# Spreading the S5 kernel-table stores over several slots with a second staging buffer, and moving the weight preparation earlier in the GLU loop

A Trainium2 kernel in Tile, reviewed for correctness before it was run.

## The reference

~~~python
import math
import jax, jax.numpy as jnp
from jax import lax
import numpy as np
D_MODEL = 1024
BATCH = 1
SEQ = 256
DEPTH = 4
CTX_LEN = 256
GRID_W = 64
N_MIXERS = 3
MIXER_POOL = 0
MIXER_SSM = 1
MIXER_NAT = 2
N_POOL_LAYERS = (DEPTH + 2) // 3
N_SSM_LAYERS = (DEPTH + 1) // 3
N_NAT_LAYERS = DEPTH // 3
POOL_WINDOWS = (2, 4, 8, 16)
POOL_GROUP = D_MODEL // len(POOL_WINDOWS)
SSM_GROUP = 16
SSM_GROUPS = D_MODEL // SSM_GROUP
SSM_STATE = 64
SSM_DT_MIN = 1e-3
SSM_DT_MAX = 1e-1
SSM_MAX_REAL = -1e-4
NAT_HEADS = 16
NAT_HEAD_DIM = D_MODEL // NAT_HEADS
NAT_ROWS = 8
NAT_COLS = 16
D_FF = 2816
FFN_CONV = 3
RMS_EPS = 1e-6
NEG_INF = -1e30
kernel_name = "hybrid_pool_s5_natten_dit"
def _ctx_read_after(i):
    return any((j % N_MIXERS) != MIXER_POOL for j in range(i + 1, DEPTH))
def _rmsnorm(x, g):
    x32 = x.astype(jnp.float32)
    y = x32 * lax.rsqrt(jnp.mean(x32 * x32, axis=-1, keepdims=True) + RMS_EPS)
    return (y * g.astype(jnp.float32)).astype(x.dtype)
def _modulate(x, shift, scale):
    return x * (1 + scale) + shift
def _pool_mixer(u, w, b, scale):
    bsz, n, _ = u.shape
    ng = len(POOL_WINDOWS)
    u32 = u.astype(jnp.float32).reshape(bsz, n, ng, POOL_GROUP)
    csum = jnp.pad(jnp.cumsum(u32, axis=1), ((0, 0), (1, 0), (0, 0), (0, 0)))
    t = np.arange(n)
    parts = []
    for gi, win in enumerate(POOL_WINDOWS):
        lo = np.clip(t - win // 2, 0, n - 1)
        hi = np.clip(t + win - 1 - win // 2, 0, n - 1)
        cnt = (hi - lo + 1).astype(np.float32)[None, :, None]
        cs = csum[:, :, gi]
        mean = (jnp.take(cs, hi + 1, axis=1) - jnp.take(cs, lo, axis=1)) / cnt
        parts.append(mean - u32[:, :, gi])
    p = jnp.stack(parts, axis=2)
    y = jnp.einsum('blgc,gcd->blgd', p, w.astype(jnp.float32)) + b.astype(jnp.float32).reshape(ng, POOL_GROUP)
    return (y.reshape(bsz, n, D_MODEL) * scale.astype(jnp.float32)).astype(u.dtype)
def _s5_discretise(a_re, a_im, log_dt, b_re, b_im):
    lam = lax.complex(jnp.minimum(a_re.astype(jnp.float32), SSM_MAX_REAL), a_im.astype(jnp.float32))
    dt = jnp.exp(log_dt.astype(jnp.float32))[:, None]
    a_bar = jnp.exp(lam * dt)
    b_bar = ((a_bar - 1.0) / lam)[:, :, None] * lax.complex(b_re.astype(jnp.float32), b_im.astype(jnp.float32))
    return a_bar, b_bar
def _scan_op(e1, e2):
    a1, h1 = e1
    a2, h2 = e2
    return a1 * a2, a2 * h1 + h2
def _diag_scan(a_bar, bu, reverse):
    a = jnp.broadcast_to(a_bar, (1, bu.shape[1]) + a_bar.shape)
    _, h = lax.associative_scan(_scan_op, (a, bu), reverse=reverse, axis=1)
    return h
def _s5_mixer(u_lat, u_ctx, a_re, a_im, log_dt, b_re, b_im, c_re, c_im, d_skip, w1, b1, w2, b2, need_ctx_out):
    def grouped(u):
        return u.astype(jnp.float32).reshape(u.shape[0], u.shape[1], SSM_GROUPS, SSM_GROUP).astype(jnp.complex64)
    ul = grouped(u_lat)
    uc = grouped(u_ctx)
    y_lat = []
    y_ctx = []
    for direction in range(2):
        reverse = direction == 1
        a_bar, b_bar = _s5_discretise(a_re[direction], a_im[direction], log_dt[direction],
                                      b_re[direction], b_im[direction])
        c_cplx = lax.complex(c_re[direction].astype(jnp.float32), c_im[direction].astype(jnp.float32))
        h_ctx = _diag_scan(a_bar, jnp.einsum('blgc,gpc->blgp', uc, b_bar), reverse)
        h0 = h_ctx[:, 0] if reverse else h_ctx[:, -1]
        bu = jnp.einsum('blgc,gpc->blgp', ul, b_bar)
        entry = -1 if reverse else 0
        bu = bu.at[:, entry].add(a_bar * h0)
        h_lat = _diag_scan(a_bar, bu, reverse)
        y_lat.append(jnp.real(jnp.einsum('blgp,gcp->blgc', h_lat, c_cplx)))
        if need_ctx_out:
            y_ctx.append(jnp.real(jnp.einsum('blgp,gcp->blgc', h_ctx, c_cplx)))
    def glu_out(y, u):
        bsz, n, _ = u.shape
        y = y.reshape(bsz, n, D_MODEL) + d_skip.astype(jnp.float32) * u.astype(jnp.float32)
        g = jax.nn.gelu(y).astype(u.dtype)
        return ((g @ w1 + b1) * jax.nn.sigmoid(g @ w2 + b2)).astype(u.dtype)
    out_lat = glu_out(y_lat[0] + y_lat[1], u_lat)
    out_ctx = glu_out(y_ctx[0] + y_ctx[1], u_ctx) if need_ctx_out else None
    return out_lat, out_ctx
def _nat_mixer(u_lat, u_ctx, w_qkv, w_o, rpb, need_ctx_out):
    bsz, n, _ = u_lat.shape
    n_ctx = u_ctx.shape[1]
    rows = n // GRID_W
    kr = min(NAT_ROWS, rows)
    scale = NAT_HEAD_DIM ** -0.5
    qkv = (u_lat @ w_qkv).reshape(bsz, rows, GRID_W, 3, NAT_HEADS, NAT_HEAD_DIM)
    q = qkv[:, :, :, 0] * scale
    k = qkv[:, :, :, 1]
    v = qkv[:, :, :, 2]
    kvc = (u_ctx @ w_qkv[:, D_MODEL:]).reshape(bsz, n_ctx, 2, NAT_HEADS, NAT_HEAD_DIM)
    kc = kvc[:, :, 0]
    vc = kvc[:, :, 1]
    r = np.arange(rows)
    row_idx = np.clip(r - kr // 2, 0, rows - kr)[:, None] + np.arange(kr)[None, :]
    k_band = k[:, row_idx]
    v_band = v[:, row_idx]
    col = np.arange(GRID_W)
    col_start = np.clip(col - NAT_COLS // 2, 0, GRID_W - NAT_COLS)
    col_mask = (col[None, :] >= col_start[:, None]) & (col[None, :] < col_start[:, None] + NAT_COLS)
    row_off = row_idx - r[:, None] + (NAT_ROWS - 1)
    col_off = np.clip(col[None, :] - col[:, None], 1 - NAT_COLS, NAT_COLS - 1) + (NAT_COLS - 1)
    bias = rpb.astype(jnp.float32)[:, row_off][:, :, :, col_off]
    bias = jnp.transpose(bias, (1, 0, 3, 2, 4))
    s_loc = jnp.einsum('brihd,brjwhd->brhijw', q, k_band).astype(jnp.float32) + bias
    s_loc = jnp.where(col_mask[:, None, :], s_loc, NEG_INF)
    s_ctx = jnp.einsum('brihd,bchd->brhic', q, kc).astype(jnp.float32)
    n_loc = kr * GRID_W
    s = jnp.concatenate([s_loc.reshape(bsz, rows, NAT_HEADS, GRID_W, n_loc), s_ctx], axis=-1)
    p = jax.nn.softmax(s, axis=-1).astype(v.dtype)
    p_loc = p[..., :n_loc].reshape(bsz, rows, NAT_HEADS, GRID_W, kr, GRID_W)
    o = (jnp.einsum('brhijw,brjwhd->brihd', p_loc, v_band)
         + jnp.einsum('brhic,bchd->brihd', p[..., n_loc:], vc))
    out_lat = o.reshape(bsz, n, D_MODEL) @ w_o
    out_ctx = None
    if need_ctx_out:
        qc = (u_ctx @ w_qkv[:, :D_MODEL]).reshape(bsz, n_ctx, NAT_HEADS, NAT_HEAD_DIM) * scale
        sc = jnp.einsum('bqhd,bkhd->bhqk', qc, kc).astype(jnp.float32)
        pc = jax.nn.softmax(sc, axis=-1).astype(vc.dtype)
        oc = jnp.einsum('bhqk,bkhd->bqhd', pc, vc)
        out_ctx = oc.reshape(bsz, n_ctx, D_MODEL) @ w_o
    return out_lat, out_ctx
def _conv_ffn(u, w_up, conv_w, conv_b, w_down):
    hid = u @ w_up
    hid = lax.conv_general_dilated(hid, conv_w[:, None, :].astype(hid.dtype), window_strides=(1,),
                                   padding=((FFN_CONV // 2, FFN_CONV // 2),),
                                   dimension_numbers=('NWC', 'WIO', 'NWC'),
                                   feature_group_count=2 * D_FF) + conv_b
    val, gate = jnp.split(hid, 2, axis=-1)
    return (jax.nn.silu(gate) * val) @ w_down
def setup_inputs(seed: int = 0) -> dict:
    key = jax.random.key(seed)
    ks = iter(jax.random.split(key, 48))
    f32 = jnp.float32
    def nrm(shape, s):
        return jax.random.normal(next(ks), shape, f32) * s
    D = D_MODEL
    F2 = 2 * D_FF
    x = nrm((BATCH, SEQ, D), 1.0)
    c = nrm((BATCH, D), 1.0)
    ctx = nrm((BATCH, CTX_LEN, D), 1.0)
    c_ctx = nrm((D,), 1.0)
    norm1_g = 1.0 + nrm((DEPTH, D), 0.05)
    norm2_g = 1.0 + nrm((DEPTH, D), 0.05)
    ada_w = nrm((DEPTH, D, 6 * D), 0.5 * D ** -0.5)
    ada_b = nrm((DEPTH, 6 * D), 0.02)
    ffn_w_up = nrm((DEPTH, D, F2), D ** -0.5)
    ffn_conv_w = nrm((DEPTH, FFN_CONV, F2), FFN_CONV ** -0.5)
    ffn_conv_b = nrm((DEPTH, F2), 0.02)
    ffn_w_down = nrm((DEPTH, D_FF, D), D_FF ** -0.5)
    pool_w = nrm((N_POOL_LAYERS, len(POOL_WINDOWS), POOL_GROUP, POOL_GROUP), POOL_GROUP ** -0.5)
    pool_b = nrm((N_POOL_LAYERS, D), 0.02)
    pool_scale = 1.0 + nrm((N_POOL_LAYERS, D), 0.1)
    ssm_shape = (N_SSM_LAYERS, 2, SSM_GROUPS, SSM_STATE)
    s5_a_re = -0.5 * jnp.exp(nrm(ssm_shape, 0.05))
    s5_a_im = math.pi * jnp.arange(SSM_STATE, dtype=f32) + nrm(ssm_shape, 0.05)
    s5_log_dt = jax.random.uniform(next(ks), (N_SSM_LAYERS, 2, SSM_GROUPS), f32,
                                   math.log(SSM_DT_MIN), math.log(SSM_DT_MAX))
    s5_b_re = nrm((N_SSM_LAYERS, 2, SSM_GROUPS, SSM_STATE, SSM_GROUP), (2 * SSM_GROUP) ** -0.5)
    s5_b_im = nrm((N_SSM_LAYERS, 2, SSM_GROUPS, SSM_STATE, SSM_GROUP), (2 * SSM_GROUP) ** -0.5)
    s5_c_re = nrm((N_SSM_LAYERS, 2, SSM_GROUPS, SSM_GROUP, SSM_STATE), (2 * SSM_STATE) ** -0.5 * 4.0)
    s5_c_im = nrm((N_SSM_LAYERS, 2, SSM_GROUPS, SSM_GROUP, SSM_STATE), (2 * SSM_STATE) ** -0.5 * 4.0)
    s5_d = nrm((N_SSM_LAYERS, D), 1.0)
    s5_w1 = nrm((N_SSM_LAYERS, D, D), D ** -0.5)
    s5_b1 = nrm((N_SSM_LAYERS, D), 0.02)
    s5_w2 = nrm((N_SSM_LAYERS, D, D), D ** -0.5)
    s5_b2 = nrm((N_SSM_LAYERS, D), 0.02)
    nat_w_qkv = nrm((N_NAT_LAYERS, D, 3 * D), D ** -0.5)
    nat_w_o = nrm((N_NAT_LAYERS, D, D), D ** -0.5)
    nat_rpb = nrm((N_NAT_LAYERS, NAT_HEADS, 2 * NAT_ROWS - 1, 2 * NAT_COLS - 1), 0.02)
    final_g = 1.0 + nrm((D,), 0.05)
    return {"x": x, "c": c, "ctx": ctx, "c_ctx": c_ctx,
            "norm1_g": norm1_g, "norm2_g": norm2_g, "ada_w": ada_w, "ada_b": ada_b,
            "ffn_w_up": ffn_w_up, "ffn_conv_w": ffn_conv_w, "ffn_conv_b": ffn_conv_b, "ffn_w_down": ffn_w_down,
            "pool_w": pool_w, "pool_b": pool_b, "pool_scale": pool_scale,
            "s5_a_re": s5_a_re, "s5_a_im": s5_a_im, "s5_log_dt": s5_log_dt,
            "s5_b_re": s5_b_re, "s5_b_im": s5_b_im, "s5_c_re": s5_c_re, "s5_c_im": s5_c_im,
            "s5_d": s5_d, "s5_w1": s5_w1, "s5_b1": s5_b1, "s5_w2": s5_w2, "s5_b2": s5_b2,
            "nat_w_qkv": nat_w_qkv, "nat_w_o": nat_w_o, "nat_rpb": nat_rpb,
            "final_g": final_g}
def reference(x, c, ctx, c_ctx, norm1_g, norm2_g, ada_w, ada_b, ffn_w_up, ffn_conv_w, ffn_conv_b, ffn_w_down,
              pool_w, pool_b, pool_scale, s5_a_re, s5_a_im, s5_log_dt, s5_b_re, s5_b_im, s5_c_re, s5_c_im,
              s5_d, s5_w1, s5_b1, s5_w2, s5_b2, nat_w_qkv, nat_w_o, nat_rpb, final_g):
    h_lat = x
    h_ctx = ctx
    cond_lat = jax.nn.silu(c)
    cond_ctx = jax.nn.silu(c_ctx)
    for i in range(DEPTH):
        kind = i % N_MIXERS
        slot = i // N_MIXERS
        ctx_out = _ctx_read_after(i)
        ctx_in = ctx_out or kind != MIXER_POOL
        mod_lat = (cond_lat @ ada_w[i] + ada_b[i])[:, None, :]
        sh1, sc1, g1, sh2, sc2, g2 = jnp.split(mod_lat, 6, axis=-1)
        u_lat = _modulate(_rmsnorm(h_lat, norm1_g[i]), sh1, sc1)
        u_ctx = None
        if ctx_in:
            mod_ctx = cond_ctx @ ada_w[i] + ada_b[i]
            csh1, csc1, cg1, csh2, csc2, cg2 = jnp.split(mod_ctx, 6, axis=-1)
            u_ctx = _modulate(_rmsnorm(h_ctx, norm1_g[i]), csh1, csc1)
        if kind == MIXER_POOL:
            y_lat = _pool_mixer(u_lat, pool_w[slot], pool_b[slot], pool_scale[slot])
            y_ctx = _pool_mixer(u_ctx, pool_w[slot], pool_b[slot], pool_scale[slot]) if ctx_out else None
        elif kind == MIXER_SSM:
            y_lat, y_ctx = _s5_mixer(u_lat, u_ctx, s5_a_re[slot], s5_a_im[slot], s5_log_dt[slot],
                                     s5_b_re[slot], s5_b_im[slot], s5_c_re[slot], s5_c_im[slot],
                                     s5_d[slot], s5_w1[slot], s5_b1[slot], s5_w2[slot], s5_b2[slot], ctx_out)
        else:
            y_lat, y_ctx = _nat_mixer(u_lat, u_ctx, nat_w_qkv[slot], nat_w_o[slot], nat_rpb[slot], ctx_out)
        h_lat = h_lat + g1 * y_lat
        v_lat = _modulate(_rmsnorm(h_lat, norm2_g[i]), sh2, sc2)
        h_lat = h_lat + g2 * _conv_ffn(v_lat, ffn_w_up[i], ffn_conv_w[i], ffn_conv_b[i], ffn_w_down[i])
        if ctx_out:
            h_ctx = h_ctx + cg1 * y_ctx
            v_ctx = _modulate(_rmsnorm(h_ctx, norm2_g[i]), csh2, csc2)
            h_ctx = h_ctx + cg2 * _conv_ffn(v_ctx, ffn_w_up[i], ffn_conv_w[i], ffn_conv_b[i], ffn_w_down[i])
    return _rmsnorm(h_lat, final_g)
_drawn_inputs = setup_inputs
def setup_inputs(seed=0):
    import zlib
    import numpy as np
    out = dict(_drawn_inputs(seed))
    spreads = {}
    factors = {'norm1_g': 2.72,
     'ffn_conv_b': 5.203,
     'pool_b': 6.705,
     's5_a_re': 8.0,
     's5_b1': 8.0,
     's5_b2': 8.0,
     'nat_rpb': 8.0}
    for name, (base, spread) in spreads.items():
        noise = np.random.default_rng([zlib.crc32(name.encode()), seed]).standard_normal(out[name].shape)
        drawn = base * np.exp(spread * noise) if base else spread * noise
        out[name] = __import__('jax').numpy.asarray(drawn.astype(out[name].dtype))
    for name, factor in factors.items():
        out[name] = (out[name] * factor).astype(out[name].dtype)
    return out
~~~

## The kernel before

This version passed the check below.

Parts that the change does not touch are left out, as marked.

~~~python
from contextlib import ExitStack
from functools import partial
import numpy as np
import concourse.bass as bass
import concourse.tile as tile
from concourse import mybir
F32 = mybir.dt.float32
F32R = mybir.dt.float32r
BF16 = mybir.dt.bfloat16
I32 = mybir.dt.int32
AF = mybir.ActivationFunctionType
ALU = mybir.AluOpType
P = 128
D = 1024
KD = D // P
T = 256
DFF = 2816
NF = DFF // P
DEPTH = 4
EPS = 1e-6
WINS = (2, 4, 8, 16)
PW = P + max(WINS) // 2
HEADS = 16
HD = 64
PARTS = ((0, 6), (6, 12), (12, 17), (17, 22))
TOT = (0, 20, 22, 22)
LEAD = ((2, 2, 2, 0), (2, 2, 5, 0))
# ... lines 28 to 30 left out
GLU = ((0, 0), (1, 0), (0, 1), (1, 1), (2, 0), (2, 1), (3, 0), (3, 1))
# ... lines 32 to 34 left out
class Net:
# ... lines 36 to 51 left out
    def bank(self, name, shape=(P, 512), i=None):
        if i is None:
            i = self.n_bank = 1 - self.n_bank
        return self.psm.tile(list(shape), F32, tag=f"misc{i}", name=name)
    def add_bg(self, gen):
        self.bg.append(gen)
    def later(self, n, fn):
        self.due.append((self.now + n, fn))
    def run_due(self, all_=False):
# ... lines 61 to 91 left out
    def _dma(self):
# ... lines 93 to 97 left out
        t = self.wp.tile([P, 2048], F32, tag="raw", name=f"raw{j}", bufs=self.rb)
# ... lines 99 to 102 left out
    def w_tile(self, x, j):
        pool, j0, j1 = self.third
        if j0 <= j < j1 and (j - j0) % 3 == 0:
            return pool.tile([P, 2048], F32R, tag=f"w{x}", name=f"w{x}{j}")
        return self.wp.tile([P, 2048], F32R, tag=f"w{x}", name=f"w{x}{j}", bufs=self.wb)
# ... lines 108 to 151 left out
    def take(self):
# ... lines 153 to 156 left out
        return self.ready.pop(j)
    def ahead(self):
        more = self.wb if self.n_prep < self.third[2] else self.wb - 1
        while self.n_prep < min(self.limit, self.n_use + more):
            self._prep()
    def consts(self):
        nc, a, cp = self.nc, self.a, self.cp
        self.h = [cp.tile([P, 2 * T], F32, tag=f"h{d}", name=f"h{d}") for d in range(KD)]
        def load(name, shape):
            t = cp.tile(shape, F32, tag=name, name=name + "_sb")
# ... lines 167 to 175 left out
        self.sel = cp.tile([P, 4, P], F32, tag="sel", name="sel_sb")
        self.ones = cp.tile([P, 32], F32, tag="ones", name="ones")
        nc.gpsimd.memset(self.ones, 1.0)
        self.unit = cp.tile([P, 2, 32], F32, tag="unit", name="unit")
# ... lines 180 to 182 left out
        self.eps = cp.tile([P, 1], F32, tag="eps", name="eps")
        nc.gpsimd.memset(self.eps, EPS)
        self.eps_d = cp.tile([P, 1], F32, tag="eps_d", name="eps_d")
        nc.gpsimd.memset(self.eps_d, EPS * D / P)
        self.act(self.cT, self.cT, AF.Silu)
        self.mods = [cp.tile([P, 2, 48], F32, tag=f"mods{l}", name=f"mods{l}") for l in range(DEPTH)]
        self.gs = [cp.tile([P, 2, 2, KD], F32, tag=f"gs{l}", name=f"gs{l}") for l in range(DEPTH)]
# ... lines 190 to 197 left out
    def ada_load(self, l, b0, nb, i, tag="ada"):
        kk = 4 // nb
        pool, bufs = (self.up_, self.u_bufs) if tag == "u8" else (self.wp, {"ada": 2, "raw": self.rb}.get(tag, self.wb))
        w = pool.tile([P, kk, nb * 512], F32, tag=tag, name=f"ada{l}_{b0}_{i}", bufs=bufs)
# ... lines 202 to 211 left out
    def ada_turn(self, l, b0, nb, ps, bank=1):
        row = self.tp.tile([P, 512], F32, tag="sq", name=f"adr{l}_{b0}", bufs=2)
# ... lines 214 to 237 left out
    def ada_vec(self, chunks, pool, bufs, wait, lag):
        for l, b0, nb, engines in chunks:
            kk = 4 // nb
            n = 512 * nb
            sums = [pool.tile([P, 2048], F32, tag="u8" if pool is self.up_ else "ada_s", name=f"ads{l}_{b0}_{c}", bufs=bufs)
                    for c in range(len(engines))]
            for i in range(KD // kk):
                self.ada_ahead()
                w = self.ada_ws.pop(0)[1]
                for c, eng in enumerate(engines):
                    for k in range(kk):
# ... lines 249 to 253 left out
                        else:
                            t = w[:, k]
                            if len(engines) > 1:
                                t = pool.tile([P, 2048], F32, tag="ada_t", name="ada_t", bufs=2)[:, :n]
                            self.act(t, w[:, k], AF.Copy, scale=x)
                            self.nc.gpsimd.tensor_add(y, y, t)
                    if i == KD // kk - 1 and c == len(engines) - 1:
                        self.ada_done = partial(self.ada_sum, l, b0, nb, sums)
                        if lag:
                            self.later(lag, self.ada_done)
                    yield False
            for i in range(wait):
                yield True
    def ada_sum(self, l, b0, nb, sums, bank=1):
# ... lines 268 to 273 left out
        next(turn)
        self.later(1, lambda: next(turn))
    def ada_gain(self, l, c, n0, nb):
        for ch in (1, 4):
# ... lines 278 to 304 left out
    def start(self, tp, limit):
        LC = (0, 1)
# ... lines 307 to 326 left out
        pp = es.enter_context(self.tc.tile_pool(name="pool0", bufs=1))
        win = pp.tile([P, 4, 2 * PW], F32, tag="win", name="win")
        all1 = pp.tile([P, P], F32, tag="all1", name="all1")
# ... lines 330 to 335 left out
        ht = [self.wp.tile([P, 2, KD * P], F32, tag="wlo", name=f"ht{i}", bufs=self.wb) for i in range(2)]
        ht = [ht[t // 2][:, t % 2] for t in range(4)]
        hps = {}
        def flip(t, ds):
            for d in ds:
                if d % 4 == 0:
                    hps[t, d // 4] = ((self.psa, "acc") if d and t < 2 else (self.psu, "up"))[0].tile(
# ... lines 343 to 355 left out
        ew = pp.tile([P, 4, T], F32, tag="ew", name="ew")
# ... lines 357 to 379 left out
        pm = es, pp, pp.tile([P, 2048], F32, tag="pw", name="pw"), win
# ... lines 381 to 384 left out
        def bank6(i, nm):
            return (self.psa.tile([P, 512], F32, tag="acc", name=nm) if i % 3 == 2 else
                    self.psu.tile([P, 512], F32, tag="up", name=nm))
# ... lines 388 to 527 left out
    def sq(self, d):
        s = self.tok()
        n = s.stop - s.start
        q = self.tp.tile([P, 2 * T], F32, tag="sq", name="sq", bufs=2)
# ... lines 532 to 536 left out
        elif d < KD - 1:
            if d == 1:
                self.sq_sum = self.tp.tile([P, 2 * T], F32, tag="sqa", name="sqa", bufs=1)
# ... lines 540 to 543 left out
    def warm(self, func):
        self.act(self.tp.tile([P, 1], F32, tag="warm", name="warm", bufs=1), self.eps, func)
# ... lines 546 to 552 left out
    def sq_pe_sq(self, d, vector):
# ... lines 554 to 556 left out
        q = self.sqs[d] = self.tp.tile([P, 2 * T], F32, tag=tag, name="sq", bufs=bufs)[:, :n]
# ... lines 558 to 572 left out
    def rsqrt(self, ps, np_):
        x, aa = (self.tp.tile([P, P], F32, tag=f"rs{i}", name=f"rs{i}", bufs=1)[:np_] for i in range(2))
# ... lines 575 to 579 left out
    def rstd_col(self):
# ... lines 581 to 584 left out
        rc = self.tp.tile([P, 4], F32, tag="rsc", name="rsc", bufs=1)
        self.nc.vector.tensor_copy(rc, pc)
        return rc
    def keep(self, n):
        if n:
            ps = self.psu.tile([P, 512], F32, tag="up", name="keep")
            for _ in range(n):
                self.mm(ps[:, :2 * P], self.eye, self.sel[:, :2].rearrange("p j n -> p (j n)"), True, True)
    def rstd(self, bank=0, also=lambda: None, apart=False, keep=(0, 0, 0)):
# ... lines 594 to 608 left out
        if apart:
            rs = [self.psa.tile([P, T], F32, tag="acc", name="rstd"), self.bank("rstd", [P, T], bank)]
# ... lines 611 to 620 left out
    def up_tiles(self, name, dtype, n):
        m = 2048 // n
        ts = [self.up_.tile([P, m, n], dtype, tag="u8", name=f"{name}{i}", bufs=self.u_bufs) for i in range(KD // m)]
# ... lines 624 to 626 left out
    def split_mod(self, l, which, conds, r, uh, ul, ds=range(KD)):
        low = self.low
        for d in ds:
            for c in conds:
                s = slice(c * T, (c + 1) * T)
                q = self.tp.tile([P, T], F32, tag="q", name="q", bufs=3)
# ... lines 633 to 642 left out
    def ffn(self, l, conds, after, adas=()):
# ... lines 644 to 647 left out
        ap_ = es.enter_context(self.tc.tile_pool(name=f"ffn{l}", bufs=1))
# ... lines 649 to 667 left out
        def conv():
            while pend:
                f, *ps = pend.pop(0)
                if full:
                    ts = [self.tp.tile([P, 2 * T], F32, tag="t", name="t", bufs=3) if j or f < NF - 1 else
                          self.tp.tile([P, 2 * T], F32, tag="sqa", name="t", bufs=1) for j in range(2)]
                else:
                    t = self.tp.tile([P, 2, T], F32, tag="t", name="t", bufs=3)
# ... lines 676 to 692 left out
        def halve():
            while gated:
                f, tv = gated.pop(0)
                hi = ap_.tile([P, n], F32R, tag="ah", name=f"ah{f}", bufs=8 if full else 10)
                lo = ap_.tile([P, n], F32R, tag="al", name=f"al{f}", bufs=8 if full else 10)
# ... lines 698 to 703 left out
        def up(f, ws, k):
            wh, wl = ws
            if k == 0:
                first[f] = [self.psu.tile([P, 512], F32, tag="up", name=f"p{j}{f}") for j in range(2)]
# ... lines 708 to 711 left out
        def pair(f):
# ... lines 713 to 755 left out
            if full:
                self.ahead()
                conv()
            else:
                flow()
                if f == 0:
                    pend.append((f, *first.pop(f)))
                    conv()
                self.ahead()
            if f in first:
                pend.append((f, *first.pop(f)))
# ... lines 767 to 774 left out
        def down(part, last):
            f0, f1 = PARTS[part]
            ws, pss, parts = {}, {}, iter(())
            def mms(d, f):
                if f == f0:
                    pss[d] = (self.psu.tile([P, 512], F32, tag="up", name=f"dn{d}") if (d in (2, 3) if full else d % 2) else
                              self.psa.tile([P, 512], F32, tag="acc", name=f"dn{d}"))
# ... lines 782 to 802 left out
            for d in range(KD):
                if d % 2 == 0:
# ... lines 805 to 807 left out
                    if not last or d in (2, 4):
                        self.ahead()
                if d not in pss:
                    for f in range(f0, f1):
# ... lines 812 to 850 left out
    def pool_load(self, l):
        es = ExitStack()
        pp = es.enter_context(self.tc.tile_pool(name=f"pool{l}", bufs=1))
        w = (pp.tile([P, 2048], F32, tag="pw", name="pw") if l else
             self.wp.tile([P, 2048], F32, tag="raw", name="pw", bufs=self.rb))
        return es, pp, w, pp.tile([P, 4, 2 * PW], F32, tag="win", name="win")
# ... lines 857 to 860 left out
    def pool_u(self, l, conds, r):
        us = self.up_tiles("pu", F32, len(conds) * T)
        for d in range(KD):
            for c in conds:
                s = slice(c * T, (c + 1) * T)
                q = self.tp.tile([P, T], F32, tag="q", name="q", bufs=3)
# ... lines 867 to 870 left out
    def pool_z(self, conds, pm, us, gp):
        for t in range(self.tok(conds).start // P, self.tok(conds).stop // P):
            xs = slice(t * P, (t + 1) * P)
            z = self.pz[t, gp] = pm[1].tile([P, 512], F32, tag="z", name=f"z{t}{gp}", bufs=8)
            ps = self.psu.tile([P, 512], F32, tag="up", name=f"pz{t}{gp}")
# ... lines 876 to 881 left out
    def pool_bias(self, l, slot, conds, pm):
        self.pbs = bs = pm[1].tile([P, 2, 2, KD], F32, tag="bs", name="bs")
# ... lines 884 to 886 left out
    def pool_y(self, conds, pm, ds, also=lambda: None):
        for d in ds:
            gp = d // 4
            xs = slice((d % 4) * P, (d % 4 + 1) * P)
            ps = (self.psa.tile([P, 512], F32, tag="acc", name=f"py{d}") if d % 2 else
                  self.psu.tile([P, 512], F32, tag="up", name=f"py{d}"))
# ... lines 893 to 899 left out
            q = self.tp.tile([P, 2 * T], F32, tag="t", name="py", bufs=3)
# ... lines 901 to 916 left out
    def s5_params(self, tp):
        nc, a, sp = self.nc, self.a, self.sp
        G, V = nc.gpsimd, nc.vector
        n = 64
# ... lines 921 to 926 left out
        raw = tp.tile([P, 3, n], F32, tag="s5raw", name="s5raw")
        G.dma_start(raw, a["s5a"])
        self.s5pw = pw = sp.tile([P, 2, 8, n], F32, tag="s5pw", name="s5pw")
        self.s5lo = lo = sp.tile([P, 2, 8, n], F32, tag="s5lo", name="s5lo")
        self.s5hi = hi = sp.tile([P, 2, 4, n], F32, tag="s5hi", name="s5hi")
        self.s5ap = ap = tp.tile([P, 2, 8, n], F32, tag="s5ap", name="s5ap")
        self.s5r8 = self.cp.tile([P, n], F32, tag="s5r8", name="s5r8")
        self.s5dm = sp.tile([P, 16], F32, tag="s5dm", name="s5dm")
        self.s5d = sp.tile([P, KD], F32, tag="s5d", name="s5d")
# ... lines 936 to 942 left out
        def new(dt=F32):
            k[0] += 1
            return tp.tile([P, n], dt, tag="s5x", name=f"s5x{k[0]}", bufs=14)
# ... lines 946 to 982 left out
        def pair(m=1, i=0):
            k[0] += 1
            if late:
                return sp.tile([P, 2, 4, n], F32, tag=("s5vt", "s5gt")[i], name=f"s5y{k[0]}", bufs=1)[:, :, :m]
            return self.tp.tile([P, 2, 4, n], F32, tag="t", name=f"s5y{k[0]}", bufs=3)[:, :, :m]
# ... lines 988 to 1002 left out
        dt = tp.tile([P, n], F32, tag="s5dt", name="s5dt")
# ... lines 1004 to 1020 left out
        w1 = tp.tile([P, 2, 1, n], F32, tag="s5w1", name="s5w1")
        tt(tt(ev, cs, ALU.mult), tt(od, sn, ALU.mult), ALU.subtract, out=w1[:, 0, 0])
        tt(tt(ev, sn, ALU.mult), tt(od, cs, ALU.mult), ALU.add, out=w1[:, 1, 0])
        wp = tp.tile([P, 2, 1, n], F32, tag="s5wp", name="s5wp")
# ... lines 1025 to 1028 left out
        lre = tp.tile([P, 2, 1, n], F32, tag="s5lam", name="s5lam")
        ts(raw[:, 0], -1e-4, ALU.min, out=lre[:, 0, 0])
        ts(lim, -1.0, ALU.mult, out=lre[:, 1, 0])
        er = tp.tile([P, n], F32, tag="s5er", name="s5er")
        xr = tt(lre[:, 0, 0], dt, ALU.mult)
        V.tensor_copy(er, exp(xr))
        A = lambda i, j=None: ap[:, :, i - 1:(j or i + 1) - 1]
# ... lines 1036 to 1043 left out
        den = tp.tile([P, n], F32, tag="s5den", name="s5den")
        tt(tt(lre[:, 0, 0], lre[:, 0, 0], ALU.mult), tt(lim, lim, ALU.mult), ALU.add, out=den)
        V.reciprocal(den, den)
        f0 = tp.tile([P, 2, 1, n], F32, tag="s5f", name="s5f0", bufs=2)
        f1 = tp.tile([P, 2, 1, n], F32, tag="s5f", name="s5f1", bufs=2)
# ... lines 1049 to 1064 left out
        new_w = lambda i: tp.tile([P, 2, 1, n], F32, tag="s5w", name=f"s5w{i}", bufs=4)
        w2, w8 = (new_w(i) for i in (2, 8))
        L = lambda i, j=None: lo[:, :, i:(j or i + 1)]
        H = lambda i: hi[:, :, i:i + 1]
# ... lines 1069 to 1078 left out
    def s5_fat(self, j):
        c, kh = divmod(j, 2)
        ps = (self.psu.tile([P, 4, P], F32, tag="up", name="s5fat") if j == 0 else
              self.psa.tile([P, 4, P], F32, tag="acc", name="s5fat") if j == 1 else self.bank("s5fat", [P, 4, P], 0))
# ... lines 1083 to 1085 left out
        t = self.tp.tile([P, 4, 2, 64], F32, tag="t", name="s5ft", bufs=3)
# ... lines 1087 to 1093 left out
    def s5_phases(self, m):
        G = self.nc.gpsimd
        rt = self.sp.tile([P, 2, 8, 64], F32, tag="s5ct", name="s5rt", bufs=2)
        tmp = self.sp.tile([P, 8, 4, 16], F32, tag="s5gt", name="s5rv", bufs=1)[:, :, :, :8]
# ... lines 1098 to 1111 left out
    def s5_tables(self):
        nc, a, sp = self.nc, self.a, self.sp
        todo = [(m, dr, hf) for m in range(KD) for dr in range(2) for hf in range(2)]
        self.s5in, self.s5bc, self.s5kb = [], [], {}
        def load(i):
            if i < len(todo):
                m, dr, hf = todo[i]
                p0 = 4 * m + 2 * hf
                if hf == 0:
                    ct = sp.tile([P, 2, 4, 16], F32, tag="s5bc", name="s5bc", bufs=2)
                    nc.sync.dma_start(ct, a["s5c"][:, :, dr, p0:p0 + 4])
                    bd = sp.tile([P, 2, 4, 2, 16], F32, tag="s5bd", name="s5bd", bufs=2)
                    nc.sync.dma_start(bd, a["s5bd"][:, :, dr, p0:p0 + 4])
                    self.s5bc.append((ct, bd))
                bt = sp.tile([P, 2, 2, 128], F32, tag="s5bt", name="s5bt", bufs=3)
# ... lines 1127 to 1129 left out
                fa = sp.tile([P, 2, 2, 128], F32, tag="s5fl", name="s5fl", bufs=2)
                src = self.dA[:, dr, p0:p0 + 2]
                nc.sync.dma_start(fa, bass.AP(tensor=src.tensor, offset=src.offset,
                                              ap=[[0, 16], [src.ap[0][0], 8], [1, 512]]))
                self.s5in.append((bt, fa))
        load(0)
        yield -0.5
        for i, (m, dr, hf) in enumerate(todo):
            for _ in range(3 if i < 2 else 0):
                next(self.s5rest, None)
            load(i + 1)
            if hf == 0:
                self.s5_states(m, dr)
            self.s5_piece(m, dr, hf)
            if i % 4 == 2:
                self.s5_phases(i // 4)
            if i == 28:
                self.s5_loads(("b0", "c0"))
            yield -2.0
        for _ in range(4):
            yield -0.1
        self.sp = None
        self.s5room.close()
        self.s5pre = self.s5room.enter_context(self.tc.tile_pool(name="s5pre", bufs=1, side="right"))
        self.s5_loads(("r2", "b3", "k2"))
    def s5_states(self, m, dr):
        nc, sp = self.nc, self.sp
        G = nc.gpsimd
        c0 = 32 * dr + 4 * m
        bc, bd = self.s5bc.pop(0)
        tg = sp.tile([P, 4, 8, 16], F32, tag="s5gt", name="s5gt", bufs=1)
        ct = sp.tile([P, 2, 4, 8, 16], F32, tag="s5ct", name="s5ct", bufs=2)
        idx = slice(None) if dr == 0 else slice(None, None, -1)
        shape = [P, 4, 8, 16]
        cre, cim = (bc[:, i][:, :, None].to_broadcast(shape) for i in range(2))
        pr, pi = (self.s5pw[:, i, :, c0:c0 + 4][:, idx].rearrange("p n j -> p j n")[:, :, :, None].to_broadcast(shape)
                  for i in range(2))
        for o, x, y, op in ((0, (cre, pr), (cim, pi), ALU.add), (1, (cre, pi), (cim, pr), ALU.subtract)):
            G.tensor_tensor(ct[:, o], *x, op=ALU.mult)
            G.tensor_tensor(tg, *y, op=ALU.mult)
            G.tensor_tensor(ct[:, o], ct[:, o], tg, op=op)
        self.s5now = bd, ct
    def s5_piece(self, m, dr, hf):
        nc, sp, V = self.nc, self.sp, self.nc.vector
        bT, fa = self.s5in.pop(0)
        ba = bT
        tv = sp.tile([P, 2, 2, 128], F32, tag="s5vt", name="s5vt", bufs=1)
        V.tensor_mul(tv, bT[:, :, ::-1], fa[:, :, 1:2].to_broadcast([P, 2, 2, 128]))
        V.tensor_mul(ba, bT, fa[:, :, 0:1].to_broadcast([P, 2, 2, 128]))
        V.tensor_sub(ba[:, :, 0], ba[:, :, 0], tv[:, :, 0])
        V.tensor_add(ba[:, :, 1], ba[:, :, 1], tv[:, :, 1])
        bd, ct = self.s5now
        def products():
            nc.sync.dma_start(self.dB[m, :, dr, 2 * hf:2 * hf + 2].rearrange("p j c g n -> p (j c g n)"),
                              ba.rearrange("p j c n -> p (j c n)"))
            if not hf:
                return
            nc.sync.dma_start(self.dC[m, :, dr], ct.rearrange("p c j n x -> p c (j n x)"))
            if dr == 0:
                self.s5kb[m] = self.bank(f"s5kb{m}", [P, 2, 8, 16], 0)
            kb = self.s5kb[m]
            for c in range(2):
                for j in range(4):
                    self.mm(kb[32 * j:32 * j + 32, dr].rearrange("p n x -> p (n x)"),
                            bd[:, c, j].rearrange("p g x -> p (g x)"),
                            ct[:, c, j].rearrange("p n x -> p (n x)"), c == 0, c == 1)
            if dr == 1:
                self.later(1, fold)
        def fold():
            kb = self.s5kb.pop(m)
            kk = sp.tile([P, 15, 16], F32, tag="s5kk", name=f"s5kk{m}", bufs=1)
            self.act(kk[:, 8:15], kb[:, 0, 1:8], AF.Copy)
            self.act(kk[:, 0:8], kb[:, 1], AF.Copy)
            V.tensor_add(kk[:, 7], kb[:, 0, 0], kk[:, 7])
            self.stt(kk[:, 7], self.s5dm, self.s5d[:, m:m + 1], kk[:, 7], ALU.mult, ALU.add)
            def store():
                for g in range(8):
                    kf = kk[16 * g:16 * g + 16]
                    src = bass.AP(tensor=kf.tensor, offset=kf.offset + 7 * 16, ap=[kf.ap[0], [-16, 8], [1, 128]])
                    nc.sync.dma_start(self.dK[m, :, g].rearrange("(c s) x -> c s x", s=8), src)
            self.later(1, store)
        self.later(1, products)
    def s5_load(self, what, m):
        if m >= KD:
            return
        q = self.nc.sync
        nm = f"s5{what}{m}"
        if what != "U":
            tag = S5HOME[f"{what}{m}"]
            pool, bufs = (self.s5pre, 1) if tag[0] == "x" else (self.wp, self.wb)
            t = pool.tile([P, 2048], F32, tag=tag, name=nm, bufs=bufs)
        if what == "U":
            q.dma_start(self.s5u[m][1].rearrange("p (g x) -> p g x", g=8), self.regroup(self.s5dU[m]))
        elif what == "b":
            q.dma_start(t, self.dB[m].rearrange("p d j c g n -> p (d j c g n)"))
            self.s5tab[what, m] = t.rearrange("p (d j c g n) -> p d j c g n", d=2, j=4, c=2, g=2)
        elif what == "c":
            q.dma_start(t, self.dC[m].rearrange("p d c x -> p (d c x)"))
            self.s5tab[what, m] = t.rearrange("p (d c j x) -> p d c j x", d=2, c=2, j=4)
        elif what == "r":
            q.dma_start(t.rearrange("p (m x) -> p m x", m=2), self.dR[m:m + 2].rearrange("m p c d g n -> p m (c d g n)"))
            for i in range(2):
                self.s5tab[what, m + i] = t.rearrange("p (m c d n) -> p m c d n", m=2, c=2, d=2)[:, i]
        else:
            q.dma_start(t.rearrange("p (m x) -> p m x", m=2), self.dK[m:m + 2].rearrange("m p g x -> p m (g x)"))
            for i in range(2):
                self.s5tab[what, m + i] = t.rearrange("p (m g x) -> p m g x", m=2, g=8)[:, i]
    def regroup(self, x):
        src = x[:, :, :]
        return bass.AP(tensor=src.tensor, offset=src.offset, ap=[[128, P], [16 * 8 * 128, 8], [1, 128]])
    def s5_ahead(self, d):
        nc = self.nc
        if d == 0:
            self.s5u, self.s5dU = {}, {}
            sc = self.cp.tile([P, KD, 2], F32, tag="s5sc", name="s5sc")
            nc.gpsimd.tensor_copy(sc, self.mods[1][:, ::-1, 0:KD].rearrange("p c m -> p m c"))
            dS = self.tc.dram_tile([16, 8, 16], F32, name="s5dS")
            nc.sync.dma_start(dS.rearrange("c g x -> g c x"), sc.rearrange("p m c -> p (m c)"))
            self.s5sh = self.cp.tile([P, 8, KD, 2], F32, tag="s5sh", name="s5sh")
            src = dS[:, :, :]
            nc.sync.dma_start(self.s5sh.rearrange("p g m c -> p (g m c)"),
                              bass.AP(tensor=src.tensor, offset=src.offset, ap=[[src.ap[0][0], 16], [0, 8], [1, 128]]))
        slot = lambda nm: self.up_.tile([P, 4 * 2 * T], F32, tag="u8", name=nm, bufs=self.u_bufs)
        if d % 4 == 0:
            self.s5us, self.s5u2 = slot(f"us{d}"), slot(f"U{d}")
        cols = slice(1024 * (d // 2 % 2), 1024 * (d // 2 % 2) + 1024)
        us = self.s5us[:, cols].rearrange("p (s m c) -> p s m c", s=8, m=2)
        for c in range(2):
            self.act(us[:, :, d % 2, 32 * (1 - c):32 * (1 - c) + 32],
                     self.h[d][:, c * T:(c + 1) * T].rearrange("p (c s) -> p s c", s=8), AF.Copy,
                     scale=self.gs[1][:, c, 0, d:d + 1])
        todo = {1: ("r0",), 3: ("U0", "k0"), 5: ("b1", "c1", "U2"), 7: ("b2", "c2", "U4")}.get(d, ())
        if d % 2:
            dU = self.s5dU[d - 1] = self.tc.dram_tile([P, 8, 128], F32, name=f"s5dU{d}")
            nc.sync.dma_start(dU.rearrange("p s x -> p (s x)"), self.s5us[:, cols])
            for m in range(2):
                u = self.s5u2[:, cols].rearrange("p (g m c) -> p g m c", g=8, m=2)[:, :, m]
                self.s5u[d - 1 + m] = u, self.s5u2[:, cols]
        self.s5_loads(todo)
    def s5_loads(self, what):
        for w in what:
            self.s5_load(w[0], int(w[1]))
    def s5_mixer(self, l):
        nc, a, V = self.nc, self.a, self.nc.vector
        LC = (0, 1)
        es = ExitStack()
        pg = es.enter_context(self.tc.tile_pool(name="s5g", bufs=1))
        scans = ExitStack()
        pp = self.s5pool = scans.enter_context(self.tc.tile_pool(name="s5m", bufs=1))
        dG = [self.tc.dram_tile([P, 8, 128], F32, name=f"s5dG{i}") for i in range(4)]
        rts, ys = [], []
        for i in range(2):
            ys.append([pp.tile([P, n], F32, tag=f"y{n}{i}", name=f"y{n}{i}", bufs=1) for n in (1028, 1024)])
# ... lines 1283 to 1285 left out
        rs = pp.tile([P, 2, 32], F32, tag="rs", name="rs")
        v = self.tp.tile([P, 2, 32, 8], F32, tag="t", name="rsm", bufs=3)
# ... lines 1288 to 1291 left out
        for i in range(2):
            rts.append([])
            for d in range(2):
                tag, bufs = ("t", 3) if i + d < 2 else ("sqa", 1)
                t = self.tp.tile([P, 2, 4, 64], F32, tag=tag, name=f"rtab{i}{d}", bufs=bufs)
                nc.gpsimd.memset(t[:, :, :, 0:1], 0.0)
                rts[i].append(t)
        U = {m: u[0] for m, u in self.s5u.items()}
# ... lines 1300 to 1307 left out
        def v_mm(m):
# ... lines 1309 to 1312 left out
            vps[m] = [self.psu.tile([P, 2, 4, 64], F32, tag="up", name=f"v{m}_{dr}") for dr in range(2)]
# ... lines 1314 to 1331 left out
        def scan(m):
            cs = self.s5tab.pop(("r", m))[:, 0][:, :, None].to_broadcast([P, 2, 2, 256])
            sn = signs[m % 2]
            g = pp.tile([P, 2, 2, 256], F32, tag="g", name="g", bufs=2) if m < KD - 1 else None
            vs = [v.rearrange("p c j n -> p c (j n)") for v in vps.pop(m)]
            xs = []
            for v, d in zip(vs, range(2)):
                x = self.tp.tile([P, 2, 256], F32, tag="sq", name="x2", bufs=2)
# ... lines 1340 to 1362 left out
        G = {}
        def z_mm(m):
            ct, kt = (self.s5tab.pop((x, m)) for x in "ck")
            u = U[m]
            if m % 4 == 0:
                G[m // 4] = (pg.tile([P, 2, 8, 2, 64], F32, tag="g8", name="G1", bufs=2) if m else
                             self.up_.tile([P, 2, 8, 2, 64], F32, tag="u8", name="G0", bufs=self.u_bufs))
            pss = [self.psa.tile([P, 4, 64], F32, tag="acc", name=f"z{m}_{g2}") for g2 in range(2)]
# ... lines 1371 to 1388 left out
        def back_in(mp):
            if mp % 2 == 0:
                gt[mp // 2] = pg.tile([P, 8, 2, 2, 64], F32, tag="g8", name=f"gt{mp}", bufs=2)
            nc.gpsimd.dma_start(
                gt[mp // 2][:, :, mp % 2].rearrange("p t m c -> p t (m c)"), self.regroup(dG[mp]))
        sp = {}
        def split_hi(mp):
            if mp % 2 == 0:
                for x in "hl":
                    sp[x] = self.up_.tile([P, 4, 8, 64], F32R, tag="u8", name=f"g{x}{mp}", bufs=self.u_bufs)
            for i in range(2):
                hi, lo = (sp[x][:, 2 * (mp % 2) + i] for x in "hl")
                self.act(hi, gt[mp // 2][:, :, mp % 2, i], AF.Copy)
                gh.append(hi.rearrange("p t c -> p (t c)"))
# ... lines 1403 to 1417 left out
        def glu_mm(dp, kh, ws, ds=(0, 1)):
            wh, wl = ws
            for i in ds:
                for k in range(4):
                    for w in range(2):
                        c0 = ((i * 4 + k) * 2 + w) * P
                        if kh == 0 and k == 0:
                            nm = f"glu{dp}{i}{w}"
                            pss[2 * dp + i, w] = (self.psu.tile([P, 512], F32, tag="up", name=nm) if dp % 2 == 0 or dp == 3 and i else
                                                  self.psa.tile([P, 512], F32, tag="acc", name=nm) if i == 0 else
# ... lines 1428 to 1431 left out
        def glu_out(d):
            p1, p2 = pss.pop((d, 0)), pss.pop((d, 1))
            sg = self.tp.tile([P, 2 * T], F32, tag="t", name="sg", bufs=3)
# ... lines 1435 to 1449 left out
            fn(m)
            self.s5_loads(ready.get((x, m), ()))
        decay(0)
        turned(0)
        decay(1)
        turned(1)
        self.s5_loads(("U6",))
        for m in range(2):
            finish_u(m, V)
            finish_u(m + 2, nc.gpsimd)
            step("v", m, v_mm)
        for m in range(KD):
            step("s", m, scan)
            if 0 < m < 5 or m == KD - 1:
                join(m - 1, V)
            if m in (4, 5):
                join(m, nc.gpsimd)
                back_in(m - 4)
            finish_u(m + 4, nc.gpsimd)
            turned(m + 2)
            decay(m + 2)
            step("v", m + 2, v_mm)
            if m == 5:
                self.limit = self.n_dma + 1
                self._fill_dma()
            if m == KD - 1:
                split_hi(1)
            if m == KD - 1:
                self.keep(8)
                z_mm(m)
            if m:
                step("z", m - 1, z_mm)
            if m in (2, 4, 6):
                back(m // 2 - 1)
            if m == 6:
                split_hi(0)
                self.limit = self.n_dma + 1
                self._fill_dma()
                self.prep_hi()
        back(3)
        self.limit = len(self.blocks)
        self._fill_dma()
        self.prep_lo()
        split_lo(0)
        split_lo(1)
        ada = [(l, 6, 4, "VV")]
        self.ada_init(ada, 5, (None, 2, 0, 0))
        self.ada_ahead(1)
        back_in(2)
        ws = self.take()
        glu_mm(0, 0, ws, (0,))
        self.ada_ahead()
        back_in(3)
        scans.close()
        self.s5room.close()
        self.ada_gen = self.ada_vec(ada, es.enter_context(self.tc.tile_pool(name="s5a", bufs=1)), 2, 0, 0)
        self.ahead()
        glu_mm(0, 0, ws, (1,))
        self.ahead()
        ws = self.take()
        split(2)
        slot()
        glu_mm(1, 0, ws)
        self.ahead()
        split(3)
        slot()
        for dp, kh in GLU[2:]:
            ws = self.take()
            glu_mm(dp, kh, ws, (0,))
            if (dp, kh) == (3, 0):
                self.ada_done()
            glu_mm(dp, kh, ws, (1,))
            self.ada_ahead()
            self.ahead()
            if kh:
                glu_out(2 * dp)
                glu_out(2 * dp + 1)
            slot()
        es.close()
    def nat_mixer(self, l):
        nc, a, V = self.nc, self.a, self.nc.vector
        LC = (0, 1)
        es = ExitStack()
        pp = es.enter_context(self.tc.tile_pool(name="nat", bufs=1))
        r = self.rstd(apart=True, keep=(1, 3, 1))
        uh, ul = self.new_u()
        parts = self.prep_parts()
        for ds in ((0, 3), (3, 5), (5, 7), (7, 8)):
            self.split_mod(l, 0, LC, r, uh, ul, range(*ds))
            next(parts, None)
        for _ in parts:
            pass
        v = pp.tile([P, 4, D], F32, tag="v", name="v")
        BIAS = 6
        biases = [pp.tile([P, 2 * T], F32, tag=f"bias{i}", name=f"bias{i}") for i in range(BIAS)]
        for t in biases:
            nc.gpsimd.memset(t[:, T:], 0.0)
        def load_bias(j):
            if j < 2 * HEADS:
                nc.sync.dma_start(biases[j % BIAS][:, :T], a["bias"][j // 4, :, j % 4])
        qh, ql, kk = ([pp.tile([P, 2, n], F32R, tag=f"{x}{i}", name=f"{x}{i}") for i in range(3)]
                      for x, n in (("qh", T), ("ql", T), ("kk", 2 * T)))
        half = [slice(0, 64), slice(64, 128)]
        for t in ql:
            for x in range(2):
                nc.gpsimd.memset(t[half[1 - x], x].bitcast(F32), 0.0)
        for j in range(BIAS):
            load_bias(j)
        for vh in range(2):
            pss = [self.psu.tile([P, 512], F32, tag="up", name=f"v{vh}{t}") if vh == 0 else
                   self.psa.tile([P, 512], F32, tag="acc", name=f"v{vh}{t}") if t < 2 else self.bank(f"v{vh}{t}")
                   for t in range(4)]
            for kq in range(2):
                wh, wl = self.take()
                for k in range(4):
                    for t in range(4):
                        d = 4 * kq + k
                        xs = slice(t * P, (t + 1) * P)
                        w = slice(512 * k, 512 * k + 512)
                        self.mm(pss[t], uh[d][:, xs], wh[:, w], d == 0, False)
                        self.mm(pss[t], uh[d][:, xs], wl[:, w], False, False)
                        self.mm(pss[t], ul[d][:, xs], wh[:, w], False, d == KD - 1)
                self.ahead()
            for t in range(4):
                self.act(v[:, t, 512 * vh:512 * vh + 512], pss[t], AF.Copy)
        self.warm(AF.Exp)
        oh, ol = [], []
        for x, o in (("h", oh), ("l", ol)):
            t = self.wp.tile([P, KD, T], F32R, tag="ada", name=f"o{x}", bufs=2)
            o.extend(t[:, j] for j in range(KD))
        def keys(b):
            def key_parts(i):
                t = kk[(2 * b + i) % 3]
                for x, xs in enumerate(half):
                    self.act(t[xs, x], ks[i][xs], AF.Copy)
                for x, xs in enumerate(half):
                    V.tensor_sub(t[half[1 - x], x], ks[i][xs], t[xs, x].bitcast(F32))
            def query_parts():
                for i in range(2):
                    m = (2 * b + i) % 3
                    for x, xs in enumerate(half):
                        for ys in half:
# ... lines 1592 to 1602 left out
            for i in range(2):
                ks.append(self.bank(f"k{b}{i}"))
                for k in range(KD):
                    mms(ks[i], i, k, 2 * T, ws)
                    if (i, k) == (0, 1):
                        self.ahead()
                    if k == KD - 1:
                        key_parts(i)
# ... lines 1611 to 1615 left out
            for i in range(2):
                for k in range(KD):
                    mms(qs[i], i, k, T, ws)
                    if (i, k) == (0, 1) and b < N // 2 - 1:
                        self.ahead()
                    if (i, k) == (1, KD - 1):
                        query_parts()
# ... lines 1623 to 1626 left out
        def score(n, i):
            g, qt = divmod(i, 2)
            ps = self.psu.tile([P, 512], F32, tag="up", name=f"s{n}_{i}")
# ... lines 1630 to 1634 left out
            p = probs[n, i] = self.tp.tile([P, 512], F32, tag=tag, name="p", bufs=bufs)
            st = pp.tile([P, 4], F32, tag="st", name="st", bufs=6)
# ... lines 1637 to 1647 left out
        def turn(n, i):
            g, qt = divmod(i, 2)
            if qt == 0:
                pts[n, g] = pp.tile([P, 4, T], F32, tag="pt", name="pt", bufs=4)
            p = probs.pop((n, i))
            ps = (self.psu.tile([P, 4, P], F32, tag="up", name=f"pt{n}_{i}") if n < N - 3 else
# ... lines 1654 to 1657 left out
        def value(n, kt):
            if kt == 0:
                ots[n] = self.psa.tile([P, 512], F32, tag="acc", name=f"o{n}")
# ... lines 1661 to 1668 left out
        N = HEADS // 2
# ... lines 1670 to 1706 left out
        pss = [self.psu.tile([P, 512], F32, tag="up", name=f"wo0{i}") for i in range(2)]
# ... lines 1708 to 1718 left out
        for b in range(4):
            if b:
                ws = self.take()
                pss = [self.psu.tile([P, 512], F32, tag="up", name=f"wo{b}{i}") for i in range(2)]
# ... lines 1723 to 1729 left out
            for i in range(2):
                if i == 0 and 0 < b < 3:
                    self.ahead()
                d = 2 * b + i
                self.stt(self.h[d][:, :T], pss[i][:, :T], self.mod(l, 2, 0, d), self.h[d][:, :T], ALU.mult, ALU.add)
# ... lines 1735 to 1738 left out
    def final(self):
        r = self.rstd()
        o = self.up_.tile([P, KD, T], F32, tag="u8", name="o", bufs=self.u_bufs)
# ... lines 1742 to 1753 left out
    def run(self):
        tc, nc, a = self.tc, self.nc, self.a
        with ExitStack() as es:
            pool = lambda n, **k: es.enter_context(tc.tile_pool(name=n, **k))
# ... lines 1758 to 1761 left out
            PS = bass.MemoryType.PSUM
# ... lines 1763 to 1777 left out
            LC, LO = (0, 1), (0,)
            self.s5room = ExitStack()
            self.sp = self.s5room.enter_context(tc.tile_pool(name="s5t", bufs=1, side="right"))
            with tc.tile_pool(name="s5p", bufs=1) as tp:
# ... lines 1782 to 1847 left out
def _layouts(i):
# ... lines 1849 to 1914 left out
    o["dmask"] = con(np.tile(np.eye(16, dtype=f), (8, 1)))
    o["s5d"] = con(i["s5_d"][0].reshape(KD, P).T)
    return o
def kernel(**inputs):
# ... lines 1919 to 1923 left out
    for name, v in lay.items():
        arrays[f"in_{name}_dram"] = v
        aps[name] = nc.dram_tensor(f"in_{name}_dram", v.shape, mybir.dt.from_np(v.dtype), kind="ExternalInput").ap()
    out = nc.dram_tensor("out_0_dram", (KD, P, T), F32, kind="ExternalOutput").ap()
# ... lines 1928 to 1933 left out
~~~

## The change

The eight small DMA stores that write each S5 convolution table `kk` to `dK` used to be issued in one burst from the sync queue. They now go out two groups at a time over four consecutive slots, so other sync-queue loads can slip between them. The staging tile gets a second buffer so the next table can be folded while the previous one is still being stored. In the GLU loop, `self.ahead()` now runs straight after `take()`, so the next weight block's load and hi/lo split start before the current block's matmuls are issued.

~~~diff
--- before.py
+++ after.py
@@ -1196,18 +1196,20 @@
             if dr == 1:
                 self.later(1, fold)
         def fold():
             kb = self.s5kb.pop(m)
-            kk = sp.tile([P, 15, 16], F32, tag="s5kk", name=f"s5kk{m}", bufs=1)
+            kk = sp.tile([P, 15, 16], F32, tag="s5kk", name=f"s5kk{m}", bufs=2)
             self.act(kk[:, 8:15], kb[:, 0, 1:8], AF.Copy)
             self.act(kk[:, 0:8], kb[:, 1], AF.Copy)
             V.tensor_add(kk[:, 7], kb[:, 0, 0], kk[:, 7])
             self.stt(kk[:, 7], self.s5dm, self.s5d[:, m:m + 1], kk[:, 7], ALU.mult, ALU.add)
-            def store():
-                for g in range(8):
+            def store(g0=0):
+                for g in range(g0, g0 + 2):
                     kf = kk[16 * g:16 * g + 16]
                     src = bass.AP(tensor=kf.tensor, offset=kf.offset + 7 * 16, ap=[kf.ap[0], [-16, 8], [1, 128]])
                     nc.sync.dma_start(self.dK[m, :, g].rearrange("(c s) x -> c s x", s=8), src)
+                if g0 < 6:
+                    self.later(1, partial(store, g0 + 2))
             self.later(1, store)
         self.later(1, products)
     def s5_load(self, what, m):
         if m >= KD:
@@ -1514,14 +1516,14 @@
         split(3)
         slot()
         for dp, kh in GLU[2:]:
             ws = self.take()
+            self.ahead()
             glu_mm(dp, kh, ws, (0,))
             if (dp, kh) == (3, 0):
                 self.ada_done()
             glu_mm(dp, kh, ws, (1,))
             self.ada_ahead()
-            self.ahead()
             if kh:
                 glu_out(2 * dp)
                 glu_out(2 * dp + 1)
             slot()
~~~

## The check

The check is the build for the chip, then a run in the instruction-level simulator with its race detector on. The run must end, and the outputs must be finite and agree with the reference within bounds. The ways it can end:

A. it passes
B. a data race: two accesses to the same memory (SBUF, PSUM or DRAM) that nothing orders, a PSUM bank conflict among them
C. a semaphore race: a wait that different increments can meet, or an increment or clear that is not ordered with a wait and can change what the wait sees
D. deadlock or hang: instructions wait on each other for ever, whether the build finds the cycle, the simulator stops, or the run times out
E. NaN or inf turns up in an output or on the way
F. wrong values: finite, but they differ from the reference by more than the check allows
G. a read of memory that was never written or still holds another tile's data, or an access out of bounds
H. the build refuses the kernel: no space, an operand or instruction that the hardware rules do not allow, or a check of the builder such as low-precision accumulation
I. the chip stops the program with an error

## The review, before the run

**1. Lifetime of `kk` against the pool close (least trusted).** `kk` lives in `sp`, the `s5t` pool. `s5_tables` ends with `for _ in range(4): yield -0.1`, then `self.s5room.close()`, and `s5pre` reopens on the same side with loads of `r2`, `b3` and `k2`.

- Call the slot of the last `s5_piece` (m=7, dr=1, hf=1) T.
- `products` runs at T+1, `fold` at T+2 and `store()` at T+3.
- Before the change nothing read `kk` after T+3.
- Now `partial(store, g0 + 2)` runs at T+4, T+5 and T+6.
- The generator resumes five times after the last piece: once after `yield -2.0`, then four times after `-0.1`.
- With exactly one resume per tick, the close falls at T+5. Groups 6 and 7, and perhaps 4 and 5, would then be stored from a closed pool.
- If the `-2.0` cost holds the generator back one more slot, the close moves to T+6. The chain then fits if `run_due` precedes the background step.

The code that advances `now` and spends the yielded values is not shown, so no visible line closes this. A late access need not be fatal: a release depends on all accessors of a tile, so the `s5pre` loads could simply wait for the late stores. It could also be refused at build or become a cycle.

**2. Reuse of `kk` between tables.** Pieces are at least one slot apart, so folds are at least four slots apart. Table m is stored at T+3 to T+6, and the next fold falls at T+6 or later. With one buffer the last store and the next fold could meet; `bufs=2` gives them separate slots. Table m+2 folds at T+10 or later, after every store of m has been traced. The tile's reads order the reuse. Safe.

**3. Initialisation and indexing.** `kk[:, 8:15]` and `kk[:, 0:8]` cover all 15 rows, so the new second slot is never read unwritten. The calls use g0 = 0, 2, 4, 6 with `range(g0, g0 + 2)`, covering groups 0 to 7 once each. `if g0 < 6` stops the chain. The source access pattern and the `dK[m, :, g]` destination are unchanged. `partial` is imported, and `later` calls its function without arguments. Safe.

**4. Readers of `dK`.** `k0` needs m=0,1 and `k2` needs m=2,3, all stored many pieces earlier. `k4` follows the same pattern. `k6` needs m=7, whose last store moves three slots later. Its load comes through the mixer's `ready` table, so it should be traced well after. The scheduler then orders load after store through the DRAM tile. Probably safe.

**5. Space.** One more `[P, 15, 16]` fp32 buffer is 960 bytes per partition. The `sp` tags sum to about 36.9 KB before and 37.9 KB after. The Trainium skill's SBUF page puts usable space at roughly 208 KiB per partition. The total of the other pools is not visible, so a small risk of overflow remains.

**6. `ahead()` moved before `glu_mm`.** After `take()` of block c, `n_use` should be c+1. Outside the `third` range, `ahead` prepares through block c+wb-1. Live blocks are c to c+wb-1, which is wb tiles for wb buffers. The slot reused is that of c-1, whose matmuls are already traced. `nat_mixer` likewise calls `ahead()` between matmuls of the block in use. In the `third` range an extra pool tile matches the extra block. The last trip prepares the same blocks as before. Safe.

**7. `ahead` against `ada_ahead`.** Their relative order changes. If adaLN loads share a tag with `raw` or `w`, the order of first writes changes too. The consumers of older tiles depend on neither new load, so a slot cycle looks unlikely.

**8. PSUM and numerics.** `s5kb`, the GLU accumulators and `ada_done` keep their order and flags. No arithmetic changes, and no manual semaphores are touched.

Chances: A 0.53, B 0.06, C 0.01, D 0.12, E 0.02, F 0.03, G 0.08, H 0.14, I 0.01.

Forecast: A.

## The result

The version deadlocked.

~~~text
DeadlockException: Deadlock detected!
  line 1930, in kernel: with tile.TileContext(nc) as tc:
~~~

## The repair

A later version passed the same check. Against the failing version:

~~~diff
--- before.py
+++ after.py
@@ -1197,24 +1197,25 @@
                 self.later(1, fold)
         def fold():
             kb = self.s5kb.pop(m)
             kk = sp.tile([P, 15, 16], F32, tag="s5kk", name=f"s5kk{m}", bufs=2)
             self.act(kk[:, 8:15], kb[:, 0, 1:8], AF.Copy)
             self.act(kk[:, 0:8], kb[:, 1], AF.Copy)
             V.tensor_add(kk[:, 7], kb[:, 0, 0], kk[:, 7])
             self.stt(kk[:, 7], self.s5dm, self.s5d[:, m:m + 1], kk[:, 7], ALU.mult, ALU.add)
             def store(g0=0):
-                for g in range(g0, g0 + 2):
+                q, n = (nc.sync, 2) if m < KD - 1 else (nc.gpsimd, 8)
+                for g in range(g0, g0 + n):
                     kf = kk[16 * g:16 * g + 16]
                     src = bass.AP(tensor=kf.tensor, offset=kf.offset + 7 * 16, ap=[kf.ap[0], [-16, 8], [1, 128]])
-                    nc.sync.dma_start(self.dK[m, :, g].rearrange("(c s) x -> c s x", s=8), src)
-                if g0 < 6:
-                    self.later(1, partial(store, g0 + 2))
+                    q.dma_start(self.dK[m, :, g].rearrange("(c s) x -> c s x", s=8), src)
+                if g0 + n < 8:
+                    self.later(1, partial(store, g0 + n))
             self.later(1, store)
         self.later(1, products)
     def s5_load(self, what, m):
         if m >= KD:
             return
         q = self.nc.sync
         nm = f"s5{what}{m}"
         if what != "U":
             tag = S5HOME[f"{what}{m}"]
@@ -1511,24 +1512,24 @@
         ws = self.take()
         split(2)
         slot()
         glu_mm(1, 0, ws)
         self.ahead()
         split(3)
         slot()
         for dp, kh in GLU[2:]:
             ws = self.take()
-            self.ahead()
             glu_mm(dp, kh, ws, (0,))
             if (dp, kh) == (3, 0):
                 self.ada_done()
             glu_mm(dp, kh, ws, (1,))
             self.ada_ahead()
+            self.ahead()
             if kh:
                 glu_out(2 * dp)
                 glu_out(2 * dp + 1)
             slot()
         es.close()
     def nat_mixer(self, l):
         nc, a, V = self.nc, self.a, self.nc.vector
         LC = (0, 1)
         es = ExitStack()
~~~

## Which parts matter

Each of these was run through the same check:

- only the part of the repair at lines 1206 to 1211 (from `for g in range(g0, g0 + 2):`) of the failing version: passed the check
- only the part of the repair at lines 1520 to 1520 (from `self.ahead()`) of the failing version: deadlocked, as before
- only the part of the repair at lines 1526 to 1526 (from `if kh:`) of the failing version: deadlocked, as before

## Why

**What the runs decide.** The repair of the `store` lines alone passes. Each GLU line of the repair, run alone, still deadlocks. The fault is therefore in the new store chain, and the `ahead()` move is harmless.

The repair narrows it further. For `m < KD - 1` it keeps two stores per slot on `nc.sync`, and it keeps `bufs=2`. Only the last table, m = 7, is treated differently: all eight stores go out in one call, on `nc.gpsimd`. What deadlocked is the spread tail of the last table.

**The arithmetic.** Call the slot of the last `s5_piece` T. Each `later(1, ...)` is one hop.

- `products` is at T+1, `fold` at T+2 and the first `store` at T+3.
- `self.later(1, partial(store, g0 + 2))` adds three hops, so the other pairs come at T+4, T+5 and T+6.
- `s5_tables` gives back control five times after that piece: once at `yield -2.0` and four times at `yield -0.1`. It then runs `self.s5room.close()`.
- At one resume per slot the close falls at T+5. The old burst at T+3 lay before it, while the new tail at T+6, perhaps with T+5, lies after it.

**The order of events.** This is the likeliest reading, not one the message spells out. In code order:

1. `kk` for m = 7 gets its slot in the `s5t` pool and its first stores are traced.
2. `self.s5room.close()` runs, `s5pre` opens on the same `side="right"`, and `self.s5_loads(("r2", "b3", "k2"))` traces its loads on `q = self.nc.sync`.
3. The remaining `kk` stores are traced, also on `nc.sync`.

The waiter is a load of step 2 into `s5pre`, over bytes of the closed pool. The holder is `kk`, taken in step 1 and not released until its last reader is done. That reader, in step 3, comes after the waiter in code order and on the same queue. The load waits for the stores, and the stores, if that queue keeps code order, stand behind the load. Scheduling happens on leaving `TileContext`, which fits a message at `with tile.TileContext(nc) as tc:` during the build.

**The repair.** With `q, n = (nc.sync, 2) if m < KD - 1 else (nc.gpsimd, 8)`, the last table goes out whole at T+3, and `if g0 + n < 8:` starts no further hop. For m = 7 no access to `kk` then comes at a later hop than in the version before the change. On this reading that removes the cycle rather than hiding it. It still relies on the yields after the last piece covering the three hops from piece to store.

**What has no part in it.** The two moved `self.ahead()` lines do not matter: the store repair passes with the moved order left in place.

**Not settled.**

- The lines that advance `now` and resume the generator are left out, so the exact slot of the close is not proven.
- `S5HOME` is left out, so which of the three loads lands in `s5pre` is inferred.
- The message does not name the instructions that wait. Tile may reorder ready work, so the shared queue may not be the whole of what held the late stores back.
- The repair changes queue and timing together. The starting version passed with a burst on `nc.sync`, which points to timing. A burst on `nc.sync` for m = 7 with the other tables spread was not run, nor was a spread tail on `nc.gpsimd`, nor extra idle yields before the close.

## On a chip

As it stands the build stops, so nothing reaches a chip. If the inferred order were forced through by hand it would hang: the Trainium skill's "DMA: Bandwidth & Descriptors" says that semaphore waits of a DMA are served on the issuing sequencer before dispatch, so a load waiting for stores queued behind it on the same sequencer would never start. That inference rests on this page and the inferred order; no run on a chip is shown.

## The review in hindsight

The review named the right place first, as "Lifetime of `kk` against the pool close (least trusted)". It counted the stores to T+6 against a close at T+5, and even wrote that the late access could "become a cycle". It then chose A and gave D only 0.12.

The step that went wrong is: "A late access need not be fatal: a release depends on all accessors of a tile, so the `s5pre` loads could simply wait for the late stores." It assumed the stores could run while the loads waited. Two visible lines argue against that: `s5_load` sets `q = self.nc.sync`, and the stores are `nc.sync.dma_start(self.dK[m, :, g]...`. On the count above the loads are traced at the close and the last stores after it, so in code order the waiter stands ahead of the work it waits for on one queue.

A second slip is the weighing. The review says that "no visible line closes this", yet forecasts a pass. The pacing code is indeed left out, but the visible count of five resumes against six hops already leaned towards failure.

Its judgements that the `kk` reuse, the indices and the moved `ahead()` were safe agree with the part runs.

## What to carry to other kernels

When work is spread over more deferred steps, recount the steps of the last trip against whatever closes the pool it uses; earlier trips have slack that the last one lacks. Here the same spreading passed for every table but the last. If an access can be traced after its pool closes, suspect a cycle rather than a mere delay, and look at the queue it is issued on: here the new owner's loads are on the same queue and, on the likeliest reading, earlier in code order.
